# A change to a kernel

A Trainium2 kernel in Tile. Each change is traced through the code before it is run; then its result is given, and at the end why.

## The inputs

From the reference program:

~~~python
D_MODEL = 1024
BATCH = 1
SEQ = 256
DEPTH = 2
CHUNK = 64
Q_BLOCK = 128
N_MIXERS = 2
EPS = 1e-6
MLA_HEADS = 16
MLA_NOPE = 64
MLA_ROPE = 32
MLA_V = 64
MLA_Q_LORA = 384
MLA_KV_LORA = 256
MLA_IN = MLA_Q_LORA + MLA_KV_LORA + MLA_ROPE
ROPE_THETA = 10000.0
SSM_EXPAND = 2
D_INNER = SSM_EXPAND * D_MODEL
SSM_HEADDIM = 64
SSM_HEADS = D_INNER // SSM_HEADDIM
SSM_GROUPS = 4
SSM_HPG = SSM_HEADS // SSM_GROUPS
SSM_STATE = 128
SSM_CONV = 4
SSM_CHUNK = CHUNK
CONV_DIM = D_INNER + 2 * SSM_GROUPS * SSM_STATE
SSM_IN = D_INNER + CONV_DIM + SSM_HEADS
D_FF = 2816
N_EXPERTS = 8
TOP_K = 2
D_EXPERT = 2816
kernel_name = "hybrid_mla_mamba2_moe_adaln_stream"
~~~

The reference program's inputs, by name, type and shape:

~~~text
x: float32 [1, 256, 1024]
c: float32 [1, 1024]
positions: int32 [1, 256]
ada_w: float32 [2, 1024, 6144]
ada_b: float32 [2, 6144]
norm_g: float32 [2, 2, 1024]
mla_w_in: float32 [1, 1024, 672]
mla_q_norm: float32 [1, 384]
mla_kv_norm: float32 [1, 256]
mla_w_uq: float32 [1, 384, 1536]
mla_w_ukv: float32 [1, 256, 2048]
mla_w_out: float32 [1, 1024, 1024]
ssm_w_in: float32 [1, 1024, 5152]
ssm_conv_w: float32 [1, 4, 3072]
ssm_conv_b: float32 [1, 3072]
ssm_dt_bias: float32 [1, 32]
ssm_a_log: float32 [1, 32]
ssm_d: float32 [1, 32]
ssm_norm: float32 [1, 2048]
ssm_w_out: float32 [1, 2048, 1024]
ffn_w_gate: float32 [1, 1024, 2816]
ffn_w_up: float32 [1, 1024, 2816]
ffn_w_down: float32 [1, 2816, 1024]
moe_w_router: float32 [1, 1024, 8]
moe_w_gate: float32 [1, 8, 1024, 2816]
moe_w_up: float32 [1, 8, 1024, 2816]
moe_w_down: float32 [1, 8, 2816, 1024]
final_norm: float32 [1024]
~~~

## The kernel

This version passes the check below. Parts that the changes do not touch are left out, as marked.

~~~python
import math
from contextlib import ExitStack
import numpy as np
import concourse.bass as bass
import concourse.tile as tile
from concourse import mybir
from concourse.bass import ds
from concourse._compat import with_exitstack
F32 = mybir.dt.float32
F32R = mybir.dt.float32r
I32 = mybir.dt.int32
U32 = mybir.dt.uint32
AF = mybir.ActivationFunctionType
ALU = mybir.AluOpType
AX = mybir.AxisListType
PSUM = bass.MemoryType.PSUM
P = 128
S = 256
D = 1024
DC = D // P
EPS = 1e-6
NH, NOPE, ROPE, VD = 16, 64, 32, 64
QL, KVL = 384, 256
DFF = 2816
DI = 2048
SH, SHD, SG, SN = 32, 64, 4, 128
HPG = SH // SG
NE = 8
ATT_SCALE = (NOPE + ROPE) ** -0.5
NEG = -1.0e30
MAGIC = 12582912.0
C_ID, C_V, C_U, C_IOTA, C_ROT, C_FREQ = 0, 128, 256, 384, 513, 641
NCONST = 642
def const_array():
    a = np.zeros((P, NCONST), np.float32)
    k = np.arange(P)[:, None]
    j = np.arange(P)[None, :]
    a[:, C_ID:C_ID + P] = k == j
    a[:, C_V:C_V + P] = k > j
    a[:, C_U:C_U + P] = k <= j
    a[:, C_IOTA:C_IOTA + P + 1] = np.arange(P + 1)
    freq = (10000.0 ** (-np.arange(0, ROPE, 2) / ROPE)).astype(np.float32)
    a[:, C_FREQ] = freq[np.arange(P) % 16]
    rot = np.arange(P) ^ 16
    a[rot, C_ROT + np.arange(P)] = np.where(np.arange(P) % 32 < 16, -1.0, 1.0)
    return a
def rows(ap, n, off=0):
    return bass.AP(tensor=ap.tensor, offset=ap.offset + off, ap=[[P, n], [1, P]])
def bcast(ap, n, off=0, parts=P):
    return bass.AP(tensor=ap.tensor, offset=ap.offset + off, ap=[[0, parts], [1, n]])
@with_exitstack
def body(ctx: ExitStack, tc, x, c, positions, ada_w, ada_b, norm_g,
         mla_w_in, mla_q_norm, mla_kv_norm, mla_w_uq, mla_w_ukv, mla_w_out,
         ssm_w_in, ssm_conv_w, ssm_conv_b, ssm_dt_bias, ssm_a_log, ssm_d, ssm_norm, ssm_w_out,
         ffn_w_gate, ffn_w_up, ffn_w_down,
         moe_w_router, moe_w_gate, moe_w_up, moe_w_down, final_norm, consts, out,
         dbg=None, stop=None):
    nc = tc.nc
    V, A, PE, G, SP = nc.vector, nc.scalar, nc.tensor, nc.gpsimd, nc.sync
    def mark(name, ap):
        if dbg is not None and name in dbg:
            SP.dma_start(dbg[name], ap)
    per = ctx.enter_context(tc.tile_pool(name="per", bufs=1, side="left"))
    rawp = ctx.enter_context(tc.tile_pool(name="rawp", bufs=8, side="left"))
    hlp = ctx.enter_context(tc.tile_pool(name="hlp", bufs=4, side="left"))
    xctx = ctx.enter_context(ExitStack())
    px = xctx.enter_context(tc.tile_pool(name="px", bufs=1, side="right"))
    dctx = ctx.enter_context(ExitStack())
    pd = dctx.enter_context(tc.tile_pool(name="pd", bufs=1, side="right"))
    nrm = dctx.enter_context(tc.tile_pool(name="nrm", bufs=2, side="right"))
    def scoped(ectx, name, bufs=1, side="right"):
        return ectx.enter_context(tc.tile_pool(name=name, bufs=bufs, side=side, reuse_waits="tile"))
    banks = {}
    def psum(ectx, **tags):
        pool = ectx.enter_context(tc.tile_pool(name="ps" + "_".join(tags), bufs=1, space=PSUM, reuse_waits="tile"))
        banks.clear()
        banks.update({t: (pool, t, n) for t, n in tags.items()})
    def pt(tag):
        pool, tag, n = banks[tag]
        return pool.tile([P, 512], F32, tag=tag, name=tag, bufs=n)
    def raw(n):
        t = rawp.tile([P, 2048], F32, tag="raw", name="raw")
        return t[:, :n]
    def load(ap, k):
        n = ap.shape[1]
        t = raw(k * n).rearrange("p (k n) -> p k n", k=k)
        SP.dma_start(t, ap.rearrange("(k p) n -> p k n", p=P))
        return t
    def load8(ap):
        return [load(ap[h * 512:(h + 1) * 512, :], 4) for h in range(2)]
    def hilo(n):
        hi = hlp.tile([P, 1024], F32R, tag="whi", name="whi")
        lo = hlp.tile([P, 1024], F32R, tag="wlo", name="wlo")
        return hi[:, :n], lo[:, :n]
    def packed(src):
        k, h, n = src.shape[1:]
        t = hlp.tile([P, 1024], F32, tag="whi", name="wcp")[:, :k * h * n]
        A.copy(t.rearrange("p (k h n) -> p k h n", k=k, h=h), src)
        return t.rearrange("p (k m) -> p k m", k=k)
    def split(hi, lo, src):
        A.copy(hi, src)
        V.tensor_sub(lo, src, hi)
    def parts(w):
        k, n = w.shape[1], w.shape[2]
        step = min(k, 1024 // n)
        res = []
        for k0 in range(0, k, step):
            hi, lo = hilo(step * n)
            hi = hi.rearrange("p (k n) -> p k n", k=step)
            lo = lo.rearrange("p (k n) -> p k n", k=step)
            split(hi, lo, w[:, k0:k0 + step, :])
            res += [(hi[:, i, :], lo[:, i, :]) for i in range(step)]
        return res
    def unit8(w, c0, n):
        return parts(w[0][:, :, c0:c0 + n]) + parts(w[1][:, :, c0:c0 + n])
    def cols(ws, sl):
        return [(hi[:, sl], lo[:, sl]) for hi, lo in ws]
    pctx = ctx.enter_context(ExitStack())
    psum(pctx, mm=5, n=2, m=1)
    cT = pd.tile([P, DC], F32, name="cT")
    SP.dma_start(cT, c.rearrange("o (k p) -> p (o k)", p=P))
    cond = pd.tile([P, DC], F32, name="cond")
    A.activation(cond, cT, AF.Silu)
    ones = per.tile([P, P], F32, name="ones")
    g2row = per.tile([P, D], F32, name="g2row")
    V.memset(ones, 1.0)
    eps_t = per.tile([P, 1], F32, name="eps_t")
    V.memset(eps_t, EPS)
    few = per.tile([P, 2], F32, name="few")
    warm, halfpi = few[:, 0:1], few[:, 1:2]
    V.memset(halfpi, math.pi / 2)
    cst = per.tile([P, NCONST], F32, name="cst")
    ident = cst[:, C_ID:C_ID + P]
    vecs = pd.tile([P, 3, P], F32, name="vecs")
    vecT = pd.tile([P, 3, P], F32, name="vecT")
    mod = pd.tile([P, 2, 48], F32, name="mod")
    def vec_block(b, n):
        ps = pt("n")
        PE.transpose(ps[:, :n], vecs[:n, b, :], ident[:n, :n])
        V.tensor_copy(vecT[:, b, :n], ps[:, :n])
    def ada_load(i, u):
        return load8(ada_w[i, :, u * 512:(u + 1) * 512])
    def ada_sum(w, acc, soon=False):
        if soon:
            V.tensor_scalar(acc, w[0][:, 0, :], cond[:, 0:1], None, op0=ALU.mult)
        else:
            A.activation(acc, w[0][:, 0, :], AF.Copy, scale=cond[:, 0:1])
        for k in range(1, DC):
            V.scalar_tensor_tensor(acc, w[k // 4][:, k % 4, :], cond[:, k:k + 1], acc, op0=ALU.mult, op1=ALU.add)
    def ada_unit(i, u, w=None, soon=False):
        acc = nrm.tile([P, 512], F32, tag="acc", name="acc")
        ada_sum(ada_load(i, u) if w is None else w, acc, soon)
        ps = pt("m")
        for m in range(4):
            PE.transpose(ps[:, m * P:(m + 1) * P], acc[:, m * P:(m + 1) * P], ident)
        dst = mod[:, i, 4 * u:4 * u + 4]
        if soon:
            V.reduce_sum(dst, ps.rearrange("p (m k) -> p m k", m=4), axis=AX.X)
        else:
            for m in range(4):
                A.activation(acc[:, m * P:(m + 1) * P], ps[:, m * P:(m + 1) * P], AF.Copy,
                             accum_out=dst[:, m:m + 1])
        V.tensor_add(dst, dst, vecT[:, 0, 48 * i + 4 * u:48 * i + 4 * u + 4])
    gsc = pd.tile([P, 2, 2, DC], F32, name="gsc")
    def make_gsc(i, t, k0=0, k1=DC):
        sc = mod[:, i, 24 * t + 8 + k0:24 * t + 8 + k1]
        g = vecT[:, 0, 96 + 16 * i + 8 * t + k0:96 + 16 * i + 8 * t + k1]
        V.scalar_tensor_tensor(gsc[:, i, t, k0:k1], sc, 1.0, g, op0=ALU.add, op1=ALU.mult)
    hT_hi = pd.tile([P, DC, S], F32R, name="hT_hi")
    hT_lo = pd.tile([P, DC, S], F32R, name="hT_lo")
    def rstd_cols(ps, src, nch, scale, newton=False):
        acc = nrm.tile([P, S], F32, tag="ss", name="ss")
        A.activation(acc, src(0), AF.Square)
        sqs = [acc]
        for k in range(1, nch):
            sq = nrm.tile([P, S], F32, tag="sq", name="sq")
            A.activation(sq, src(k), AF.Square)
            if k == nch - 3 and not newton:
                A.activation(warm, sq[:, 0:1], AF.Sqrt)
            if k < nch - 2:
                V.tensor_add(acc, acc, sq)
            else:
                sqs.append(sq)
        for i, sq in enumerate(sqs):
            for j in range(2):
                PE.matmul(ps[:, S + j:S + j + 1], sq[:, j * P:(j + 1) * P], ones[:, 0:1],
                          start=(i == 0 and j == 0), stop=(i == len(sqs) - 1), skip_group_check=True)
        rt = nrm.tile([P, 6], F32, tag="r", name="r")
        r, ms, t = rt[:, 0:2], rt[:, 2:4], rt[:, 4:6]
        if newton:
            V.tensor_scalar(ms, ps[:, S:S + 2], scale, EPS, op0=ALU.mult, op1=ALU.add)
            V.tensor_scalar(t.bitcast(I32), ms.bitcast(I32), 1, None, op0=ALU.arith_shift_right)
            V.tensor_scalar(r.bitcast(I32), t.bitcast(I32), -1.0, float(0x5f3759df), op0=ALU.mult, op1=ALU.add)
            for _ in range(3):
                V.tensor_mul(t, r, r)
                V.scalar_tensor_tensor(t, t, -0.5, ms, op0=ALU.mult, op1=ALU.mult)
                V.scalar_tensor_tensor(r, t, 1.5, r, op0=ALU.add, op1=ALU.mult)
        else:
            A.activation(r, ps[:, S:S + 2], AF.Sqrt, bias=eps_t, scale=scale)
            V.reciprocal(r, r)
        return r
    def rstd_of(src, nch, scale, newton=False):
        ps = pt("n")
        r = rstd_cols(ps, src, nch, scale, newton)
        diag = nrm.tile([P, S], F32, tag="ss", name="diag")
        for j in range(2):
            V.tensor_scalar(diag[:, j * P:(j + 1) * P], ident, r[:, j:j + 1], None, op0=ALU.mult)
        PE.matmul(ps[:, :S], ones, diag, start=True, stop=True)
        return ps[:, :S]
    def x_rstd():
        return rstd_of(lambda k: xT[:, k, :], DC, 1.0 / D)
    def normmod(i, t, r=None, ks=range(DC), whole=None):
        r = x_rstd() if r is None else r
        for k in ks:
            g, sh = gsc[:, i, t, k:k + 1], mod[:, i, 24 * t + k:24 * t + k + 1]
            tt = nrm.tile([P, S], F32, tag="tt", name="tt")
            V.scalar_tensor_tensor(tt, xT[:, k, :], g, r, op0=ALU.mult, op1=ALU.mult)
            if whole is not None:
                A.activation(whole[:, k, :], tt, AF.Identity, bias=sh)
                continue
            a = A.activation(hT_hi[:, k, :], tt, AF.Identity, bias=sh)
            v = V.scalar_tensor_tensor(hT_lo[:, k, :], tt, sh, hT_hi[:, k, :], op0=ALU.add, op1=ALU.subtract)
        return None if whole is not None else (a, v)
    def behind(ectx, insts):
        for i in insts:
            ectx.enter_context(tc.issue_after(i.ins))
    def mm3(ps, pairs, first=True, last=True, skip=False):
        n = len(pairs)
        for i, ((whi, wlo), (ahi, alo)) in enumerate(pairs):
            PE.matmul(ps, whi, ahi, start=(first and i == 0), stop=False, skip_group_check=skip)
            PE.matmul(ps, whi, alo, start=False, stop=False, skip_group_check=skip)
            PE.matmul(ps, wlo, ahi, start=False, stop=(last and i == n - 1), skip_group_check=skip)
    def kouter(regions, act):
        n = len(act)
        for k in range(n):
            for ps, first, ws, sl in regions:
                mm3(ps, [((ws[k][0][:, sl], ws[k][1][:, sl]), act[k])], first=first and k == 0,
                    last=k == n - 1, skip=True)
    def halves(ps, ws):
        return [(ps[:, t * S:(t + 1) * S], t == 0, ws, slice(t * 128, (t + 1) * 128)) for t in range(2)]
    def resid(ps, k, i, t):
        V.scalar_tensor_tensor(xT[:, k, :], ps, mod[:, i, 24 * t + 16 + k:24 * t + 17 + k], xT[:, k, :],
                               op0=ALU.mult, op1=ALU.add)
    xT = px.tile([P, DC, S], F32, name="xT")
    act = [(hT_hi[:, k, :], hT_lo[:, k, :]) for k in range(DC)]
    with ExitStack() as lctx:
        mp = scoped(lctx, "mla")
        mctx = lctx.enter_context(ExitStack())
        mi = scoped(mctx, "mlap")
        hctx = lctx.enter_context(ExitStack())
        mh = scoped(hctx, "mlah")
        h32 = mh.tile([P, DC, S], F32, name="h32")
        def win_load(k0, n):
            return load(mla_w_in[0, k0 * P:(k0 + n) * P, :], n)
        aw = {0: ada_load(0, 0)}
        SP.dma_start(cst[:, 0:P], consts[:, 0:P])
        SP.dma_start(vecs[0:96, 0, :], rows(ada_b, 96))
        SP.dma_start(vecs[96:128, 0, :], rows(norm_g, 32))
        SP.dma_start(vecs[0:3, 2, :], rows(mla_q_norm, 3))
        SP.dma_start(vecs[3:5, 2, :], rows(mla_kv_norm, 2))
        SP.dma_start(vecs[5:21, 2, :], rows(ssm_norm, 16))
        x_in = load(x[0], 2)
        aw[2] = ada_load(0, 2)
        win = [win_load(0, 3)]
        aw[1] = ada_load(0, 1)
        aw[3] = ada_load(0, 3)
        win += [win_load(3, 3), win_load(6, 2)]
        pos_i = mi.tile([P, S], I32, tag="t2", name="pos_i", bufs=2)
        SP.dma_start(pos_i, bcast(positions, S))
        SP.dma_start(cst[:, P:], consts[:, P:])
        vec_block(0, 128)
        vec_block(2, 21)
        ada_unit(0, 0, aw[0], soon=True)
        for q in range(4):
            ps = pt("n")
            for i in range(4):
                cc, j = 2 * q + i // 2, i % 2
                PE.transpose(ps[:, i * P:(i + 1) * P], x_in[:, j, cc * P:(cc + 1) * P], ident)
            A.copy(xT[:, 2 * q:2 * q + 2, :], ps.rearrange("p (a s) -> p a s", a=2))
        r = x_rstd()
        ada_unit(0, 2, aw[2], soon=True)
        make_gsc(0, 0, 0, 4)
        normmod(0, 0, r, range(4), whole=h32)
        ps_kv, ps_rq, ps_q = pt("mm"), pt("mm"), pt("mm")
        kv = [(ps_kv[:, t * S:(t + 1) * S], t == 0, slice(QL + t * P, QL + (t + 1) * P)) for t in range(2)]
        rq = [(ps_rq[:, 0:S], True, slice(2 * P, 3 * P)),
              (ps_rq[:ROPE, S:2 * S], False, slice(QL + KVL, QL + KVL + ROPE))]
        qq = [(ps_q[:, t * S:(t + 1) * S], t == 0, slice(t * P, (t + 1) * P)) for t in range(2)]
        def win_mm(k, regions):
            for ps, first, sl in regions:
                PE.matmul(ps, win[k // 3][:, k % 3, sl], h32[:, k, :], start=first and k == 0, stop=k == DC - 1,
                          skip_group_check=True)
        for k in range(4):
            win_mm(k, kv + rq + qq)
        ada_unit(0, 1, aw[1], soon=True)
        ada_unit(0, 3, aw[3], soon=True)
        make_gsc(0, 0, 4, 8)
        normmod(0, 0, r, range(4, 8), whole=h32)
        mark("h", h32)
        qT = mp.tile([98, NH, S], F32, name="qT")
        kT = mp.tile([98, NH, S], F32, name="kT")
        G.memset(qT[96:98], 0.0)
        G.memset(qT[96:98, :, 128:192], 1.0)
        G.memset(qT[96:97, :, 128:192], 0.0)
        G.memset(qT[96:97, :, 0:64], 1.0)
# ... lines 306 to 309 left out
        pr = mh.tile([P, 5, S], F32, name="pr")
        def latent(k0, n, g0):
            r = rstd_of(lambda k: pr[:, k0 + k, :], n, 1.0 / (n * P))
            lat = mi.tile([P, n, S], F32, name=f"lat{k0}")
            for k in range(n):
                V.scalar_tensor_tensor(lat[:, k, :], pr[:, k0 + k, :], vecT[:, 2, g0 + k:g0 + k + 1], r,
                                       op0=ALU.mult, op1=ALU.mult)
            return lat
        def rope(src, n):
            tr = mi.tile([P, S], F32, tag="tr", name="tr", bufs=2)[:n]
            t1 = mi.tile([P, S], F32, tag="t1", name="t1", bufs=2)[:n]
            t2 = mi.tile([P, S], F32, tag="t2", name="t2", bufs=2)[:n]
            A.copy(tr, src)
            ps = pt("mm")
            PE.matmul(ps[:n, :S], cst[:n, C_ROT:C_ROT + n], tr, start=True, stop=True)
            V.tensor_mul(t1, tr, ct[:n, :])
            V.tensor_mul(t2, ps[:n, :S], st[:n, :])
            return t1, t2
        def mm32(ps, lhs, rhs, n):
            for k in range(n):
                PE.matmul(ps, lhs(k), rhs(k), start=(k == 0), stop=(k == n - 1))
        for k in range(4, 8):
            win_mm(k, kv)
        A.copy(pr[:, 3:5, :], ps_kv.rearrange("p (t s) -> p t s", t=2))
        ckv = latent(3, 2, 3)
        for reg in (qq, rq):
            for k in range(4, 8):
                win_mm(k, reg)
        A.copy(pr[:, 0:2, :], ps_q.rearrange("p (t s) -> p t s", t=2))
        A.copy(pr[:, 2, :], ps_rq[:, 0:S])
        cq = latent(0, 3, 0)
        ct = mp.tile([P, S], F32, name="ct")
        st = mp.tile([P, S], F32, name="st")
        ang = mi.tile([P, S], F32, tag="t1", name="ang", bufs=2)
        kk = mi.tile([P, S], F32, tag="tr", name="kk", bufs=2)
        V.tensor_copy(ang, pos_i)
        V.tensor_scalar(ang, ang, cst[:, C_FREQ:C_FREQ + 1], None, op0=ALU.mult)
        V.tensor_scalar(kk, ang, 1.0 / (2 * math.pi), None, op0=ALU.mult)
        V.tensor_scalar(kk, kk, MAGIC, None, op0=ALU.add)
        V.tensor_scalar(kk, kk, MAGIC, None, op0=ALU.subtract)
        pieces, rest = [], 2 * math.pi
        for bits in (5, 17, 26, None):
            v = rest if bits is None else math.floor(rest * 2 ** bits) / 2 ** bits
            pieces.append(v)
            rest -= v
        for v in pieces:
            V.scalar_tensor_tensor(ang, kk, -v, ang, op0=ALU.mult, op1=ALU.add)
        V.tensor_scalar(ang, ang, 3.1415925, -3.1415925, op0=ALU.min, op1=ALU.max)
        A.activation(st, ang, AF.Sin)
        V.scalar_tensor_tensor(kk, ang, -1.0, ang, op0=ALU.mult, op1=ALU.max)
        A.activation(ct, kk, AF.Sin, bias=halfpi, scale=-1.0)
        mark("ct", ct)
        mark("st", st)
        t1, t2 = rope(ps_rq[:ROPE, S:2 * S], ROPE)
        V.tensor_add(kT[64:96, 0, :], t1, t2)
        for h0, n in ((1, 1), (2, 2), (4, 4), (8, 8)):
            G.tensor_copy(kT[64:96, h0:h0 + n, :], kT[64:96, 0:n, :])
        v_sb = mp.tile([P, 2, NH * VD], F32, name="v_sb")
        wkv = [load(mla_w_ukv[0, k * P:(k + 1) * P, :], 1)[:, 0, :].rearrange("p (h n) -> p h n", h=NH)
               for k in range(2)]
        wk = [packed(wkv[k][:, :, 0:64].unsqueeze(1)) for k in range(2)]
        for t in range(8):
            ps = pt("mm")
            mm32(ps[:, :S], lambda k: wk[k][:, 0, t * P:(t + 1) * P], lambda k: ckv[:, k, :], 2)
            A.copy(kT[0:64, 2 * t, :], ps[0:64, :S])
            A.copy(kT[0:64, 2 * t + 1, :], ps[64:128, :S])
        for j in range(2):
            for nh in range(2):
                ps = pt("mm")
                mm32(ps, lambda k: ckv[:, k, j * P:(j + 1) * P], lambda k: wkv[k][:, 8 * nh:8 * nh + 8, 64:128], 2)
                V.tensor_copy(v_sb[:, j, nh * 512:(nh + 1) * 512], ps)
        hctx.close()
        pctx.close()
        psum(lctx, sc=2, tp=2, o=1, mm=2, m=1)
        mw = scoped(lctx, "mlaw", 2)
        wo = []
        def queries(b):
            w = load(mla_w_uq[0, :, b * 384:(b + 1) * 384], 3).rearrange("p k (h n) -> p k h n", h=4)
            wn, wr = packed(w[:, :, :, 0:64]), packed(w[:, :, :, 64:96])
            for t in range(2):
                ps = pt("mm")
                mm32(ps[:, :S], lambda k: wn[:, k, t * P:(t + 1) * P], lambda k: cq[:, k, :], 3)
                A.copy(qT[0:64, 4 * b + 2 * t, :], ps[0:64, :S])
                A.copy(qT[0:64, 4 * b + 2 * t + 1, :], ps[64:128, :S])
            ps = pt("mm")
            mm32(ps[:, :S], lambda k: wr[:, k, :], lambda k: cq[:, k, :], 3)
            t1, t2 = rope(ps[:, :S], P)
            V.tensor_add(t1, t1, t2)
            for q in range(4):
                A.copy(qT[64:96, 4 * b + q, :], t1[32 * q:32 * q + 32, :])
        def attend(hp):
            ops = pt("o")
            for h2 in range(2):
# ... lines 403 to 406 left out
                mx = mw.tile([P, 2], F32, tag="mx", name="mx")
                V.reduce_max(mx[:, 0:1], sc[:, 0:128], axis=AX.X)
                V.reduce_max(mx[:, 1:2], sc[:, 128:384], axis=AX.X)
                V.tensor_scalar(mx, mx, -ATT_SCALE, None, op0=ALU.mult)
                pe = mw.tile([P, 384], F32, tag="pe", name="pe", bufs=3)
                sm = mw.tile([P, 2], F32, tag="sm", name="sm")
                A.activation(pe[:, 0:128], sc[:, 0:128], AF.Exp, bias=mx[:, 0:1], scale=ATT_SCALE,
                             accum_out=sm[:, 0:1])
                A.activation(pe[:, 128:384], sc[:, 128:384], AF.Exp, bias=mx[:, 1:2], scale=ATT_SCALE,
                             accum_out=sm[:, 1:2])
                V.reciprocal(sm, sm)
                V.tensor_scalar(pe[:, 0:128], pe[:, 0:128], sm[:, 0:1], None, op0=ALU.mult)
                V.tensor_scalar(pe[:, 128:384], pe[:, 128:384], sm[:, 1:2], None, op0=ALU.mult)
                tp = pt("tp")
                for i in range(3):
                    PE.transpose(tp[:, i * P:(i + 1) * P], pe[:, i * P:(i + 1) * P], ident)
                pT = mw.tile([P, 384], F32, tag="pT", name="pT", bufs=3)
                A.copy(pT, tp[:, :384])
                r0 = h2 * 64
                vs = slice(h * 64, h * 64 + 64)
                PE.matmul(ops[r0:r0 + 64, 0:128], v_sb[:, 0, vs], pT[:, 0:128], start=True, stop=True)
                PE.matmul(ops[r0:r0 + 64, 128:256], v_sb[:, 0, vs], pT[:, 128:256], start=True, stop=False)
                PE.matmul(ops[r0:r0 + 64, 128:256], v_sb[:, 1, vs], pT[:, 256:384], start=False, stop=True)
            split(hT_hi[:, hp, :], hT_lo[:, hp, :], ops[:, :S])
        for b in range(4):
            queries(b)
            attend(2 * b)
            attend(2 * b + 1)
            ada_unit(0, 4 + b)
        mark("qT", qT)
        mark("kT", kT)
        mark("v", v_sb)
        for half in range(2):
            w = load8(mla_w_out[0, :, half * 512:(half + 1) * 512])
            for m in range(2):
                ps = pt("mm")
                ws = unit8(w, m * 256, 256)
                for t in range(2):
                    mm3(ps[:, t * S:(t + 1) * S], list(zip(cols(ws, slice(t * P, (t + 1) * P)), act)))
                for t in range(2):
                    resid(ps[:, t * S:(t + 1) * S], 4 * half + 2 * m + t, 0, 0)
            ada_unit(0, 8 + half)
        make_gsc(0, 1)
    mark("x1", xT)
    if stop == "mla":
        return
    with ExitStack() as lctx:
# ... lines 454 to 459 left out
        def ffn_gu(s):
            n = min(512, DFF - 512 * s)
            wg = load8(ffn_w_gate[0, :, s * 512:s * 512 + n])
            wu = load8(ffn_w_up[0, :, s * 512:s * 512 + n])
            ahi = fw.tile([P, 4, S], F32R, tag="ahi", name="ahi")
            alo = fw.tile([P, 4, S], F32R, tag="alo", name="alo")
            for u in range(n // 256):
                pg, pu = pt("gu"), pt("gu")
                wgs = unit8(wg, u * 256, 256)
                if s == 0 and u == 0:
                    wus = unit8(wu, u * 256, 256)
                    kouter(halves(pg, wgs) + halves(pu, wus), act)
                    behind(lctx, normed)
                else:
                    kouter(halves(pg, wgs), act)
                    wus = unit8(wu, u * 256, 256)
                    kouter(halves(pu, wus), act)
                sg = fw.tile([P, 512], F32, tag="sg", name="sg")
# ... lines 478 to 481 left out
            return ahi, alo, n // P
        def ffn_down(s, ahi, alo, nch):
            last = s == nsl - 1
            for u in range(nch // 2):
                r0 = s * 512 + u * 256
                ws = parts(load(ffn_w_down[0, r0:r0 + 256, :], 2))
                for m in range(DC):
                    sl = slice(m * 128, (m + 1) * 128)
                    for k in range(2):
                        kk = 2 * u + k
                        mm3(yps[m // 2][:, (m % 2) * S:(m % 2 + 1) * S],
                            [((ws[k][0][:, sl], ws[k][1][:, sl]), (ahi[:, kk, :], alo[:, kk, :]))],
                            first=(s == 0 and kk == 0 and m % 2 == 0),
                            last=(last and kk == nch - 1), skip=True)
        SP.dma_start(g2row, bcast(ada_b, D, off=2 * 6 * D - D))
        todo = [(0, 10), (0, 11)] + [(1, u) for u in range(8)]
        prev = None
        for s in range(nsl):
            cur = ffn_gu(s)
            if prev is not None:
                ffn_down(s - 1, *prev)
            prev = cur
            for i, u in todo[2 * s:2 * s + 2]:
                ada_unit(i, u)
        ffn_down(nsl - 1, *prev)
        make_gsc(1, 0)
        for k in range(DC):
            resid(yps[k // 2][:, (k % 2) * S:(k % 2 + 1) * S], k, 0, 1)
    mark("x2", xT)
    if stop == "ffn":
        return
    with ExitStack() as lctx:
# ... lines 514 to 518 left out
        sp2 = scoped(tctx, "ssm2")
        SP.dma_start(vecs[0:96, 1, :], rows(ssm_conv_w, 96))
        SP.dma_start(vecs[96:120, 1, :], rows(ssm_conv_b, 24))
        hrow = sp1.tile([P, 2, SH], F32, name="hrow")
        SP.dma_start(hrow[:, 0, :], bcast(ssm_dt_bias, SH))
        SP.dma_start(hrow[:, 1, :], bcast(ssm_a_log, SH))
        d_bc = sp1.tile([P, SH], F32, name="d_bc")
        SP.dma_start(d_bc, bcast(ssm_d, SH))
        vec_block(1, 120)
        dcol = sp1.tile([P, 16], F32, name="dcol")
        dv = d_bc.rearrange("p (c t) -> p c t", t=2)
        V.tensor_copy(dcol[0:64, :], dv[0:64, :, 0])
        V.tensor_copy(dcol[64:128, :], dv[64:128, :, 1])
        pick = sp1.tile([SH, SH], F32R, name="pick")
        V.tensor_copy(pick, ident[:SH, :SH])
        vmask = cst[:, C_V:C_V + P]
        umask = cst[:, C_U:C_U + P]
        normed = normmod(1, 0)
        wr = load(ssm_w_in[0, :, 5120:5152], DC)
        wb = load8(ssm_w_in[0, :, 4096:4608])
        wdt = parts(wr)
        wb0 = unit8(wb, 0, 256)
        ps, psb0 = pt("in"), pt("in")
        kouter(halves(psb0, wb0) + [(ps[:32, :S], True, wdt, slice(0, 32))], act)
        behind(lctx, normed)
        xr = sp2.tile([SH, S], F32, name="xr")
# ... lines 545 to 548 left out
        dt = sp1.tile([P, 2, SH], F32, name="dt")
        da = sp1.tile([P, 2, SH], F32, name="da")
        xb, e, z, w, q = (sp2.tile([P, 2, SH], F32, name=n) for n in ("xb", "e", "z", "w", "q"))
        V.tensor_tensor(xb, tp[:, :2 * SH].rearrange("p (j h) -> p j h", j=2),
                        hrow[:, 0, :].unsqueeze(1).to_broadcast([P, 2, SH]), ALU.add)
        V.scalar_tensor_tensor(e, xb, -1.0, xb, op0=ALU.mult, op1=ALU.max)
        A.activation(e, e, AF.Exp, scale=-1.0)
        A.activation(hrow[:, 1, :], hrow[:, 1, :], AF.Exp)
        V.tensor_scalar(z, e, 2.0, None, op0=ALU.add)
        V.reciprocal(z, z)
        V.tensor_mul(z, z, e)
        V.tensor_mul(w, z, z)
        V.tensor_scalar(q, w, 1.0 / 15.0, None, op0=ALU.mult)
        for d in (13, 11, 9, 7, 5, 3):
            V.scalar_tensor_tensor(q, q, 1.0 / d, w, op0=ALU.add, op1=ALU.mult)
        V.scalar_tensor_tensor(q, q, 1.0, z, op0=ALU.add, op1=ALU.mult)
        V.tensor_scalar(xb, xb, 0.0, None, op0=ALU.max)
        V.scalar_tensor_tensor(dt, q, 2.0, xb, op0=ALU.mult, op1=ALU.add)
        V.scalar_tensor_tensor(da, dt, -1.0, hrow[:, 1, :].unsqueeze(1).to_broadcast([P, 2, SH]),
                               op0=ALU.mult, op1=ALU.mult)
        cum_hi = sp1.tile([SH, S], F32R, name="cum_hi")
        cum_lo = sp1.tile([SH, S], F32R, name="cum_lo")
        pcum = sp1.tile([P, 2, SH], F32, name="pcum")
        cum = sp2.tile([SH, S], F32, name="cum")
# ... lines 573 to 582 left out
        def unit(w, u, evac, ps=None):
            if ps is None:
                ws = unit8(w, u * 256, 256)
                ps = pt("in")
                kouter(halves(ps, ws), act)
            for t in range(2):
                evac(2 * u + t, ps[:, t * S:(t + 1) * S])
        def conv(dst, ps, ch):
            cw = lambda j: vecT[:, 1, 24 * j + ch:24 * j + ch + 1]
            t = sc_.tile([P, S], F32, tag="cv", name="cv")
            A.activation(t, ps, AF.Identity, bias=vecT[:, 1, 96 + ch:97 + ch], scale=cw(3))
            for j in range(1, 4):
                V.scalar_tensor_tensor(t[:, j:], ps[:, :S - j], cw(3 - j), t[:, j:],
                                       op0=ALU.mult, op1=ALU.add)
            A.activation(dst, t, AF.Silu)
        bT = sp2.tile([P, SG, S], F32, name="bT")
        cmT = sp2.tile([P, SG, S], F32, name="cmT")
# ... lines 600 to 602 left out
        for u in range(2):
            unit(wc, u, lambda t, ps: conv(cmT[:, t, :], ps, 20 + t))
        mark("bT", bT)
        mark("cT", cmT)
        cb0 = sp1.tile([P, SG, S], F32, name="cb0")
        cb1 = sp1.tile([P, SG, P], F32, name="cb1")
# ... lines 609 to 619 left out
        def ssm_xdt(g, xg):
            xdt = sw.tile([P, 2, 512], F32, tag="xdt", name="xdt", bufs=1)
            for j in range(2):
                ps = pt("s")
                for t in range(4):
                    PE.transpose(ps[:, t * P:(t + 1) * P], xg[:, t, j * P:(j + 1) * P], ident)
                V.tensor_tensor(xdt[:, j, :].rearrange("p (h d) -> p h d", h=HPG),
                                ps.rearrange("p (h d) -> p h d", h=HPG),
                                dt[:, j, HPG * g:HPG * g + HPG].unsqueeze(2).to_broadcast([P, HPG, SHD]),
                                ALU.mult)
            return xdt
        def ssm_steps(g, q, m0, m1):
            ps = pt("s")
            for i in range(2):
                h = HPG * g + 2 * q + i
                one = pick[:, h:h + 1].to_broadcast([SH, P])
                PE.matmul(ps[:, i * S:(i + 1) * S], one, cum_hi, start=True, stop=False)
                PE.matmul(ps[:, i * S:(i + 1) * S], one, cum_lo, start=False, stop=True)
            for i in range(2):
                h = HPG * g + 2 * q + i
                A.activation(m0[:, 2 * q + i, :], ps[:, i * S:(i + 1) * S], AF.Relu,
                             bias=pcum[:, 0, h:h + 1], scale=-1.0)
                A.activation(m1[:, 2 * q + i, :], ps[:, i * S + P:(i + 1) * S], AF.Relu,
                             bias=pcum[:, 1, h:h + 1], scale=-1.0)
        def ssm_decay(g, m0, m1):
            A.activation(m0, m0, AF.Exp, scale=-1.0)
            A.activation(m1, m1, AF.Exp, scale=-1.0)
            V.tensor_mul(m0, m0, cb0[:, g, :].unsqueeze(1).to_broadcast([P, HPG, S]))
            V.tensor_mul(m1, m1, cb1[:, g, :].unsqueeze(1).to_broadcast([P, HPG, P]))
# ... lines 649 to 664 left out
        def ssm_norm_of(g, xg, zg):
            r = rstd_of(lambda k: xg[:, k, :], 4, 1.0 / 512, newton=True)
            yhi = sw.tile([P, 4, S], F32R, tag="zg", name="yhi", bufs=3)
            ylo = sw.tile([P, 4, S], F32R, tag="xg", name="ylo", bufs=3)
            for t in range(4):
                gn = vecT[:, 2, 5 + 4 * g + t:6 + 4 * g + t]
                V.scalar_tensor_tensor(xg[:, t, :], xg[:, t, :], gn, r, op0=ALU.mult, op1=ALU.mult)
                split(yhi[:, t, :], ylo[:, t, :], xg[:, t, :])
            return yhi, ylo
        def ssm_out(g, u, yhi, ylo):
            r0 = g * 512 + u * 256
            ws = parts(load(ssm_w_out[0, r0:r0 + 256, :], 2))
            for m in range(DC):
                sl = slice(m * 128, (m + 1) * 128)
                for k in range(2):
                    kk = 2 * u + k
                    mm3(yps[m // 2][:, (m % 2) * S:(m % 2 + 1) * S],
                        [((ws[k][0][:, sl], ws[k][1][:, sl]), (yhi[:, kk, :], ylo[:, kk, :]))],
                        first=(g == 0 and kk == 0 and m % 2 == 0),
                        last=(g == SG - 1 and kk == 3), skip=True)
        def last_gate(u):
            acc = nrm.tile([P, 512], F32, tag="acc", name="acc")
            ada_sum(ada_load(1, u), acc)
            sl = slice((u - 10) * 512, (u - 9) * 512)
            ps = pt("m")
            PE.matmul(ps, ones, acc, start=True, stop=True)
            V.tensor_add(g2row[:, sl], ps, g2row[:, sl])
        def decay_tiles():
            return (sw.tile([P, HPG, S], F32, tag="m0", name="m0"), sw.tile([P, HPG, P], F32, tag="m1", name="m1"))
# ... lines 694 to 698 left out
        for g in range(SG):
            xg = sw.tile([P, 4, S], F32, tag="xg", name="xg", bufs=3)
            zg = sw.tile([P, 4, S], F32, tag="zg", name="zg", bufs=3)
# ... lines 702 to 747 left out
    psum(rctx, tr=4, c=1, o=1, lg=1)
    x_tok = ep.tile([P, 2, D], F32, name="x_tok")
    xt_hi = ep.tile([P, 2, D], F32R, name="xt_hi")
    xt_lo = ep.tile([P, 2, D], F32R, name="xt_lo")
    wrt = er.tile([P, DC, NE], F32, name="wrt")
    wrg = er.tile([P, DC, NE], F32, name="wrg")
    SP.dma_start(wrt, moe_w_router[0].rearrange("(k p) n -> p k n", p=P))
    gain = ep.tile([P, DC], F32, name="gain")
    shift = ep.tile([P, DC], F32, name="shift")
# ... lines 757 to 763 left out
    lg0 = er.tile([P, NE], F32, name="lg0")
    V.tensor_copy(lg0, ps_lg[:, 2 * NE:3 * NE])
    ssq = er.tile([P, 2, 2], F32, name="ssq")
    r = er.tile([P, 2], F32, name="r")
    junk = er.tile([P, 512], F32, name="junk")
# ... lines 769 to 781 left out
    A.activation(r, r, AF.Sqrt, bias=eps_t, scale=1.0 / D)
    V.reciprocal(r, r)
    lg = er.tile([P, 2, NE], F32, name="lg")
# ... lines 785 to 788 left out
    top = er.tile([P, 2, 8], F32, name="top")
    tix = er.tile([P, 2, 8], U32, name="tix")
    tif = er.tile([P, 2, 2], F32, name="tif")
    wts = er.tile([P, 2, 4], F32, name="wts")
    m12 = er.tile([P, 2, 2, NE], F32, name="m12")
    sel = ep.tile([P, 2, NE], F32, name="sel")
    gates = ep.tile([P, 2, NE], F32, name="gates")
    pos = ep.tile([P, 2, NE], F32, name="pos")
# ... lines 797 to 805 left out
    ps = pt("c")
# ... lines 807 to 812 left out
    rr = ep.tile([P, 2, 2], F32R, name="rr")
    split(rr[:, 0, :], rr[:, 1, :], r)
    for (q, j), ps in pst.items():
# ... lines 816 to 828 left out
    ej = ep.tile([P, 2, S + 2 * NE], F32R, name="ej")
    zero = er.tile([P, 1], F32, name="zero")
# ... lines 831 to 835 left out
    cmx = ep.tile([P, 1], F32, name="cmx")
    cnt_i = ep.tile([P, 1], I32, name="cnt_i")
    ps = pt("o")
# ... lines 839 to 846 left out
    fn_row = ep.tile([P, D], F32, name="fn_row")
    def slots(dst, posc):
        for j in range(2):
            V.tensor_scalar(dst[:, j, :], iota, posc(j), None, op0=ALU.is_equal)
    def gather(sel2, n):
        hi = ew.tile([P, 2, DC, P], F32R, tag="xe_hi", name="xe_hi")
        lo = ew.tile([P, 2, DC, P], F32R, tag="xe_lo", name="xe_lo")
        m = n * P
        ps = pt("t")
# ... lines 856 to 859 left out
        rs = ew.tile([P, 2 * P], F32, tag="rs", name="rs", bufs=1)
        A.copy(rs[:, :m], ps[:, :m])
        for cc in range(DC):
# ... lines 863 to 866 left out
            tt = ew.tile([P, 2 * P], F32, tag="gt", name="gt")
# ... lines 868 to 873 left out
    SL = ((0, 1024), (1024, 1024), (2048, 768))
    class Expert:
        def __init__(self, wg, wu, wd, pe, gcol, xhi, xlo):
            self.wg, self.wu, self.wd, self.pe, self.gcol = wg, wu, wd, pe, gcol
            self.xhi, self.xlo = xhi, xlo
            self.acc, self.a, self.at = {}, {}, {}
        def prep(self):
            ps = pt("t")
            n = S + 2 * NE
            for j in range(2):
                PE.matmul(ps[:, :n], self.pe[:, j, :], ej[:, j, :], start=(j == 0), stop=(j == 1))
            self.pT = ew.tile([P, S], F32R, tag="peT", name="peT")
            A.copy(self.pT, ps[:, :S])
            self.gs = ew.tile([P, 1], F32, tag="gs", name="gs")
            self.gcol(self.gs, ps[:, S:S + 2 * NE].rearrange("p (z e) -> p z e", z=2))
        def stream(self, which, s):
            w = self.wg if which == "g" else self.wu
            c0, n = SL[s]
            acc = [pt("a") for _ in range(2)]
            for u in range(4):
                wr = load(w[u * 256:u * 256 + 256, c0:c0 + n], 2)
                ws = parts(wr)
                for k in range(2):
                    kk = 2 * u + k
                    self.acc3(acc, n, self.xhi[:, kk, :], self.xlo[:, kk, :], *ws[k],
                              kk == 0, kk == DC - 1)
            self.acc[which, s] = acc
        @staticmethod
        def acc3(banks, n, ahi, alo, whi, wlo, first, last):
            for a, w, f, l in ((ahi, whi, first, False), (ahi, wlo, False, False), (alo, whi, False, last)):
                for b in range((n + 511) // 512):
                    m = min(512, n - 512 * b)
                    PE.matmul(banks[b][:, :m], a, w[:, b * 512:b * 512 + m], start=f, stop=l)
        def silu(self, s):
            n = SL[s][1]
            self.sg = ew.tile([P, 1024], F32, tag="sg", name="sg")
            for b, bank in enumerate(self.acc["g", s]):
                m = min(512, n - 512 * b)
                A.activation(self.sg[:, b * 512:b * 512 + m], bank[:, :m], AF.Silu)
        def mul(self, s):
            n = SL[s][1]
            for b, bank in enumerate(self.acc["u", s]):
                m = min(512, n - 512 * b)
                sl = slice(b * 512, b * 512 + m)
                V.tensor_mul(self.sg[:, sl], self.sg[:, sl], bank[:, :m])
            self.a[s] = self.sg
        def tr(self, s):
            n = SL[s][1] // P
            self.at[s] = []
            for q in range(0, n, 4):
                m = min(4, n - q)
                hi = ew.tile([P, 4, P], F32R, tag="at_hi", name="at_hi")
                lo = ew.tile([P, 4, P], F32R, tag="at_lo", name="at_lo")
# ... lines 927 to 932 left out
        def down(self, s):
            c0, n = SL[s]
            if s == 0:
                self.y = [pt("y") for _ in range(2)]
            for q in range(0, n // P, 2):
                ws = parts(load(self.wd[c0 + q * P:c0 + (q + 2) * P, :], 2))
                for k in range(2):
                    kk = q + k
                    self.acc3(self.y, D, *self.at[s][kk], *ws[k],
                              c0 + kk == 0, c0 // P + kk == DFF // P - 1)
        def scatter(self):
            yg = ew.tile([P, D], F32, tag="sg", name="yg")
            yhi = ew.tile([P, D], F32R, tag="yhi", name="yhi", bufs=1)
            ylo = ew.tile([P, D], F32R, tag="ylo", name="ylo", bufs=1)
# ... lines 947 to 959 left out
    for e in range(NE):
        if e % 2 == 0:
            psel = ew.tile([P, 2, 2, P], F32R, tag="psel", name="psel")
# ... lines 963 to 999 left out
    with tc.If(count > P):
        pos2 = ep.tile([P, 2, NE], F32, name="pos2")
        V.tensor_scalar(pos2, pos, float(P), None, op0=ALU.subtract)
        ecur = ep.tile([P, 1], F32, name="ecur")
        V.memset(ecur, 0.0)
        with tc.For_i(0, NE, 1) as ei:
            pick = ew.tile([P, NE], F32, tag="pick", name="pick")
            pcur = ew.tile([P, 2, NE + 1], F32, tag="pcur", name="pcur")
            V.tensor_scalar(pick, iota8, ecur, None, op0=ALU.is_equal)
            psel = ew.tile([P, 2, 2, P], F32R, tag="psel", name="psel")
# ... lines 1010 to 1015 left out
            def gcol(dst, src):
                gm = ew.tile([P, 2, NE], F32, tag="gm", name="gm")
                V.tensor_mul(gm, src, pick.unsqueeze(1).to_broadcast([P, 2, NE]))
                V.reduce_sum(dst, gm, axis=AX.XY)
# ... lines 1020 to 1034 left out
    ssq = ep.tile([P, 2], F32, name="ssq")
    for j in range(2):
        ot = ew.tile([P, D], F32, tag="sg", name="ot")
# ... lines 1038 to 1043 left out
_INS = ["x", "c", "positions", "ada_w", "ada_b", "norm_g",
# ... lines 1045 to 1048 left out
def kernel(**inputs):
# ... lines 1050 to 1054 left out
    for name, a in given:
        arrays[f"in_{name}_dram"] = a
        args.append(nc.dram_tensor(f"in_{name}_dram", a.shape, mybir.dt.from_np(a.dtype),
                                   kind="ExternalInput").ap())
    args.append(nc.dram_tensor("out_0_dram", (1, S, D), F32, kind="ExternalOutput").ap())
# ... lines 1060 to 1064 left out
~~~

## The check

Each version is built for the chip and then run in the instruction-level simulator with its race detector on. The run must end, and the outputs must be finite and agree with the reference within bounds. A version can fail by a data race, a semaphore race, a deadlock, NaN or inf, wrong values, a read of memory that it has not written, or a refusal by the build. The simulator fills memory that was never written with NaN and refuses most reads of bytes that still belong to an earlier tile. Tile gives a tile its slot at its first write; tiles of one tag take their slots in the order in which the code first writes them, while other ready work may be reordered; a deadlock over slots is found when the kernel is built.

## Change 1, to the kernel above

~~~diff
--- before.py
+++ after.py
@@ -29,7 +29,7 @@
 ATT_SCALE = (NOPE + ROPE) ** -0.5
 NEG = -1.0e30
 MAGIC = 12582912.0
-C_ID, C_V, C_U, C_IOTA, C_ROT, C_FREQ = 0, 128, 256, 384, 513, 641
+C_ID, C_FREQ, C_V, C_U, C_IOTA, C_ROT = 0, 128, 129, 257, 385, 514
 NCONST = 642
 def const_array():
     a = np.zeros((P, NCONST), np.float32)
@@ -140,27 +140,40 @@
         V.tensor_copy(vecT[:, b, :n], ps[:, :n])
     def ada_load(i, u):
         return load8(ada_w[i, :, u * 512:(u + 1) * 512])
-    def ada_sum(w, acc, soon=False):
-        if soon:
-            V.tensor_scalar(acc, w[0][:, 0, :], cond[:, 0:1], None, op0=ALU.mult)
-        else:
-            A.activation(acc, w[0][:, 0, :], AF.Copy, scale=cond[:, 0:1])
+    def ada_sum(w, acc):
+        A.activation(acc, w[0][:, 0, :], AF.Copy, scale=cond[:, 0:1])
         for k in range(1, DC):
             V.scalar_tensor_tensor(acc, w[k // 4][:, k % 4, :], cond[:, k:k + 1], acc, op0=ALU.mult, op1=ALU.add)
-    def ada_unit(i, u, w=None, soon=False):
+    def ada_unit(i, u):
         acc = nrm.tile([P, 512], F32, tag="acc", name="acc")
-        ada_sum(ada_load(i, u) if w is None else w, acc, soon)
+        ada_sum(ada_load(i, u), acc)
         ps = pt("m")
         for m in range(4):
             PE.transpose(ps[:, m * P:(m + 1) * P], acc[:, m * P:(m + 1) * P], ident)
         dst = mod[:, i, 4 * u:4 * u + 4]
-        if soon:
-            V.reduce_sum(dst, ps.rearrange("p (m k) -> p m k", m=4), axis=AX.X)
-        else:
-            for m in range(4):
-                A.activation(acc[:, m * P:(m + 1) * P], ps[:, m * P:(m + 1) * P], AF.Copy,
-                             accum_out=dst[:, m:m + 1])
+        for m in range(4):
+            A.activation(acc[:, m * P:(m + 1) * P], ps[:, m * P:(m + 1) * P], AF.Copy,
+                         accum_out=dst[:, m:m + 1])
         V.tensor_add(dst, dst, vecT[:, 0, 48 * i + 4 * u:48 * i + 4 * u + 4])
+    def ada_soon(i, u, w, pe):
+        acc = nrm.tile([P, 512], F32, tag="acc", name="acc")
+        ps = pt("m")
+        first = True
+        for k in range(DC):
+            wk = w[k // 4][:, k % 4, :]
+            if k in pe:
+                for m in range(4):
+                    PE.matmul(ps[:, m:m + 1], wk[:, m * P:(m + 1) * P], cond[:, k:k + 1],
+                              start=k == pe[0] and m == 0, stop=False, skip_group_check=True)
+            elif first:
+                V.tensor_scalar(acc, wk, cond[:, k:k + 1], None, op0=ALU.mult)
+                first = False
+            else:
+                V.scalar_tensor_tensor(acc, wk, cond[:, k:k + 1], acc, op0=ALU.mult, op1=ALU.add)
+        for m in range(4):
+            PE.matmul(ps[:, m:m + 1], acc[:, m * P:(m + 1) * P], ones[:, 0:1],
+                      start=False, stop=True, skip_group_check=True)
+        V.tensor_add(mod[:, i, 4 * u:4 * u + 4], ps[:, 0:4], vecT[:, 0, 48 * i + 4 * u:48 * i + 4 * u + 4])
     gsc = pd.tile([P, 2, 2, DC], F32, name="gsc")
     def make_gsc(i, t, k0=0, k1=DC):
         sc = mod[:, i, 24 * t + 8 + k0:24 * t + 8 + k1]
@@ -201,7 +214,8 @@
         return r
     def rstd_of(src, nch, scale, newton=False):
         ps = pt("n")
-        r = rstd_cols(ps, src, nch, scale, newton)
+        return spread(ps, rstd_cols(ps, src, nch, scale, newton))
+    def spread(ps, r):
         diag = nrm.tile([P, S], F32, tag="ss", name="diag")
         for j in range(2):
             V.tensor_scalar(diag[:, j * P:(j + 1) * P], ident, r[:, j:j + 1], None, op0=ALU.mult)
@@ -252,35 +266,63 @@
         h32 = mh.tile([P, DC, S], F32, name="h32")
         def win_load(k0, n):
             return load(mla_w_in[0, k0 * P:(k0 + n) * P, :], n)
+        SP.dma_start(cst[:, 0:C_V], consts[:, 0:C_V])
+        x_in = load(x[0], 2)
+        pos_i = mi.tile([P, S], I32, tag="t2", name="pos_i", bufs=2)
+        SP.dma_start(pos_i, bcast(positions, S))
         aw = {0: ada_load(0, 0)}
-        SP.dma_start(cst[:, 0:P], consts[:, 0:P])
         SP.dma_start(vecs[0:96, 0, :], rows(ada_b, 96))
         SP.dma_start(vecs[96:128, 0, :], rows(norm_g, 32))
+        aw[2] = ada_load(0, 2)
         SP.dma_start(vecs[0:3, 2, :], rows(mla_q_norm, 3))
         SP.dma_start(vecs[3:5, 2, :], rows(mla_kv_norm, 2))
         SP.dma_start(vecs[5:21, 2, :], rows(ssm_norm, 16))
-        x_in = load(x[0], 2)
-        aw[2] = ada_load(0, 2)
         win = [win_load(0, 3)]
         aw[1] = ada_load(0, 1)
         aw[3] = ada_load(0, 3)
         win += [win_load(3, 3), win_load(6, 2)]
-        pos_i = mi.tile([P, S], I32, tag="t2", name="pos_i", bufs=2)
-        SP.dma_start(pos_i, bcast(positions, S))
-        SP.dma_start(cst[:, P:], consts[:, P:])
-        vec_block(0, 128)
-        vec_block(2, 21)
-        ada_unit(0, 0, aw[0], soon=True)
+        SP.dma_start(cst[:, C_V:], consts[:, C_V:])
+        ct = mp.tile([P, S], F32, name="ct")
+        st = mp.tile([P, S], F32, name="st")
+        ang = mi.tile([P, S], F32, tag="t1", name="ang", bufs=2)
+        kk = mi.tile([P, S], F32, tag="tr", name="kk", bufs=2)
+        V.tensor_copy(ang, pos_i)
+        V.tensor_scalar(ang, ang, cst[:, C_FREQ:C_FREQ + 1], None, op0=ALU.mult)
+        V.tensor_scalar(kk, ang, 1.0 / (2 * math.pi), None, op0=ALU.mult)
+        V.tensor_scalar(kk, kk, MAGIC, None, op0=ALU.add)
+        V.tensor_scalar(kk, kk, MAGIC, None, op0=ALU.subtract)
+        pieces, rest = [], 2 * math.pi
+        for bits in (5, 17, 26, None):
+            v = rest if bits is None else math.floor(rest * 2 ** bits) / 2 ** bits
+            pieces.append(v)
+            rest -= v
+        for v in pieces:
+            V.scalar_tensor_tensor(ang, kk, -v, ang, op0=ALU.mult, op1=ALU.add)
+        V.tensor_scalar(ang, ang, 3.1415925, -3.1415925, op0=ALU.min, op1=ALU.max)
+        A.activation(st, ang, AF.Sin)
+        V.scalar_tensor_tensor(kk, ang, -1.0, ang, op0=ALU.mult, op1=ALU.max)
+        A.activation(ct, kk, AF.Sin, bias=halfpi, scale=-1.0)
+        mark("ct", ct)
+        mark("st", st)
+        r = nrm.tile([P, 2], F32, tag="r", name="r")
+        for j in range(2):
+            sq = rawp.tile([P, D], F32, tag="raw", name="sq")
+            A.activation(sq, x_in[:, j, :], AF.Square, accum_out=r[:, j:j + 1])
+        A.activation(r, r, AF.Sqrt, bias=eps_t, scale=1.0 / D)
+        V.reciprocal(r, r)
         for q in range(4):
-            ps = pt("n")
+            ps = pt("mm")
             for i in range(4):
                 cc, j = 2 * q + i // 2, i % 2
                 PE.transpose(ps[:, i * P:(i + 1) * P], x_in[:, j, cc * P:(cc + 1) * P], ident)
             A.copy(xT[:, 2 * q:2 * q + 2, :], ps.rearrange("p (a s) -> p a s", a=2))
-        r = x_rstd()
-        ada_unit(0, 2, aw[2], soon=True)
+        r = spread(pt("n"), r)
+        vec_block(0, 128)
+        ada_soon(0, 0, aw[0], (5, 6, 7))
+        ada_soon(0, 2, aw[2], (3, 6, 7))
         make_gsc(0, 0, 0, 4)
         normmod(0, 0, r, range(4), whole=h32)
+        vec_block(2, 21)
         ps_kv, ps_rq, ps_q = pt("mm"), pt("mm"), pt("mm")
         kv = [(ps_kv[:, t * S:(t + 1) * S], t == 0, slice(QL + t * P, QL + (t + 1) * P)) for t in range(2)]
         rq = [(ps_rq[:, 0:S], True, slice(2 * P, 3 * P)),
@@ -292,8 +334,8 @@
                           skip_group_check=True)
         for k in range(4):
             win_mm(k, kv + rq + qq)
-        ada_unit(0, 1, aw[1], soon=True)
-        ada_unit(0, 3, aw[3], soon=True)
+        ada_soon(0, 1, aw[1], (3, 7))
+        ada_soon(0, 3, aw[3], (3, 6, 7))
         make_gsc(0, 0, 4, 8)
         normmod(0, 0, r, range(4, 8), whole=h32)
         mark("h", h32)
@@ -338,28 +380,6 @@
         A.copy(pr[:, 0:2, :], ps_q.rearrange("p (t s) -> p t s", t=2))
         A.copy(pr[:, 2, :], ps_rq[:, 0:S])
         cq = latent(0, 3, 0)
-        ct = mp.tile([P, S], F32, name="ct")
-        st = mp.tile([P, S], F32, name="st")
-        ang = mi.tile([P, S], F32, tag="t1", name="ang", bufs=2)
-        kk = mi.tile([P, S], F32, tag="tr", name="kk", bufs=2)
-        V.tensor_copy(ang, pos_i)
-        V.tensor_scalar(ang, ang, cst[:, C_FREQ:C_FREQ + 1], None, op0=ALU.mult)
-        V.tensor_scalar(kk, ang, 1.0 / (2 * math.pi), None, op0=ALU.mult)
-        V.tensor_scalar(kk, kk, MAGIC, None, op0=ALU.add)
-        V.tensor_scalar(kk, kk, MAGIC, None, op0=ALU.subtract)
-        pieces, rest = [], 2 * math.pi
-        for bits in (5, 17, 26, None):
-            v = rest if bits is None else math.floor(rest * 2 ** bits) / 2 ** bits
-            pieces.append(v)
-            rest -= v
-        for v in pieces:
-            V.scalar_tensor_tensor(ang, kk, -v, ang, op0=ALU.mult, op1=ALU.add)
-        V.tensor_scalar(ang, ang, 3.1415925, -3.1415925, op0=ALU.min, op1=ALU.max)
-        A.activation(st, ang, AF.Sin)
-        V.scalar_tensor_tensor(kk, ang, -1.0, ang, op0=ALU.mult, op1=ALU.max)
-        A.activation(ct, kk, AF.Sin, bias=halfpi, scale=-1.0)
-        mark("ct", ct)
-        mark("st", st)
         t1, t2 = rope(ps_rq[:ROPE, S:2 * S], ROPE)
         V.tensor_add(kT[64:96, 0, :], t1, t2)
         for h0, n in ((1, 1), (2, 2), (4, 4), (8, 8)):
~~~

### Trace

1. Hunks in the diff's order:
 - Constants: `C_FREQ` moves to column 128, and `C_V`, `C_U`, `C_IOTA`, `C_ROT` to 129, 257, 385, 514.
 - `ada_sum`/`ada_unit` lose `soon` and `w`. The new `ada_soon` uses tag `acc` (nrm, 2 bufs), PSUM tag `m` (1 bank) and `vecT[:, 0]`.
 - `rstd_of` is split, and `spread` holds the diag part.
 - Prologue loads: `x_in` and `pos_i` now come ahead of `aw[0]`, and the `cst` split is at column 129. The order of `raw` tiles (8 bufs) changes.
 - The sine block moves up (tags `t1`, `tr`, tiles `ct`, `st`).
 - The statistics of x now come from `x_in`, with two `sq` tiles on tag `raw`.
 - The x transposes use `mm` (5 banks). `spread(pt("n"), r)` now precedes `vec_block(0, 128)`. `vec_block(2, 21)` moves after `normmod`.
 - Four `ada_unit` calls become `ada_soon` with PE lists (5,6,7), (3,6,7), (3,7), (3,6,7).
 - The old sine block is removed.

2. Constants. The widths are 128, 1, 128, 128, 129, 128. They give 0–127, 128, 129–256, 257–384, 385–513, 514–641, which ends at NCONST 642 with no overlap. `const_array` and the readers use the names. The DMA of `cst[:, 0:C_V]` brings columns 0–128, so the identity and `C_FREQ` are written before the sine block. `C_ROT` comes with the second DMA, ahead of `rope`.

3. `ada_soon` arithmetic, for u=0 and pe=(5,6,7). k=0 is `tensor_scalar` into `acc`, and k=1..4 accumulate into it. k=5, m=0 has start True; m=1..3 and k=6,7 have start False. Do columns 1–3 start from stale sums? The Trainium skill's PSUM page says a first matmul with the flag clears bits over the whole 2 KiB bank in the quadrants written, so columns 1–3 find clear bits and overwrite. M is 128, which covers all four quadrants. The last four matmuls add `acc` summed over partitions by `ones[:, 0:1]`. The value is sum over k and p of w·cond, as before. Operands are F32 in SBUF and the output is PSUM; `V.tensor_add` has one PSUM input. Legal.

4. Statistics. `x_in[:, j, :]` holds token j*128+p, so `accum_out=r[:, j:j+1]` is that token's sum of squares. Sqrt with scale 1/D and bias `eps_t`, then the reciprocal, matches the old r. `spread` broadcasts it by `ones` times diag. Its `ps[:, :S]` is fully written with start=True. Values agree.

5. Moved sine block: `pos_i` is loaded before `V.tensor_copy(ang, pos_i)`; `halfpi` is set earlier. `t1`, `tr` and `t2` each have two buffers, and later `rope` calls follow in code order. Nothing is read unwritten.

6. Slots of tag `raw`, eight of them, numbered in first-write order. `x_in` is 1 (2×1024 floats), aw[0] is 2–3, aw[2] is 4–5, win[0] is 6 (3×672=2016 floats), aw[1] is 7–8. All slots are now in use. Then aw[3] is tiles 9–10, the two later `win` loads are 11–12, and the two `sq` tiles are 13–14. Six releases are needed before tile 14 is written. Which can occur without `sq`?

7. `x_in` is read by `A.activation(sq, x_in[:, j, :], AF.Square, ...)`, so its release follows the write of tile 14. It cannot supply tiles 9–14. win[0] is read by `win_mm`, which needs `h32`, then `normmod`, then r, then both `sq` writes. It cannot supply them either.

8. aw[0] is read by `ada_soon(0, 0, ...)`: V operations and matmuls into the first `m` tile, needing only `cond` and `aw[0]`. These may be reordered ahead of the waiting work, so aw[0] gives two slots. Tiles 9–10 take them.

9. aw[2]: `ada_soon(0, 2, aw[2], (3, 6, 7))` has PE reads in both halves (k=3 in the first, 6 and 7 in the second), and those write a new `m` tile. `psum(pctx, mm=5, n=2, m=1)` gives one `m` bank. It is released only after the first unit's closing `V.tensor_add(mod..., ps[:, 0:4], vecT[:, 0, ...])`. That reads `vecT[:, 0]`, written by `vec_block(0, 128)`. What does that block wait for?

10. `vec_block` takes `pt("n")`. In code order the `n` tile before it is that of `r = spread(pt("n"), r)`, first written by `PE.matmul(ps[:, :S], ones, diag, ...)`. Tag `n` has two banks, so space is not the obstacle. But tiles of one tag are first written in code order, so the transpose in `vec_block(0, 128)` follows the spread matmul, which needs diag, r and both `sq` tiles. Hence `vecT[:, 0]`, the release of the first `m` tile, and the PE reads of aw[2] all stand behind tile 14.

11. aw[1]: `ada_soon(0, 1, aw[1], (3, 7))` also has a PE read in each half, on a still later `m` tile. It is blocked the same way.

12. Count: two releases (aw[0]) against six needed. Tile 11, `win_load(3, 3)`, has no slot; tile 13 stands behind it. The cycle is: `win` load 11 → a free `raw` slot → x_in or aw[2] → `sq` write → tile 11. Could `sq` go ahead of 11 and 12? The tag order forbids it, and after 9–10 no slot is free for it anyway.

13. Does the earlier version close this? There, `vec_block(0, 128)` was the first user of `n` and `x_in` was read only by transposes, so aw[0], x_in and aw[2] were freed without any new `raw` tile. The two changes, `sq` on `raw` and spread ahead of `vec_block`, make the ring together with `ada_soon`, whose PE reads go into the one `m` bank and whose closing `V.tensor_add` reads `vecT[:, 0]`.

14. Remaining: the x transposes use four `mm` tiles, each released by its `A.copy`, and the projection tiles then take three of five banks. No fault there.

15. Weighing: arithmetic, layout and operand rules hold. The `raw` ring does not depend on timing, since it follows from slot counts and tag order, and it is met when the kernel is built. The forecast is a deadlock over slots. What would overturn it is `vec_block`'s `n` tile being written ahead of spread's, against the code order.

Verdict before the run: it deadlocks (chance of passing: 9 in 100).

### Result

The version deadlocked.

~~~text
DeadlockException: Deadlock detected!
Tile m_219 (needed by I-223, InstMatmult from kernel.py::166) is waiting for a slot of tag 'm' (without tag= or offset=, a tile's tag is its name) of pool 'psmm_n_m' (bufs=1); all of that tag's slots are held by m_195.
Tile acc_306 (needed by I-308, InstTensorScalarPtr from kernel.py::169) is waiting for a slot of tag 'acc' (without tag= or offset=, a tile's tag is its name) of pool 'nrm' (bufs=2); all of that tag's slots are held by acc_218, acc_285.
Tile raw_133 (needed by I-134, InstDMACopy from kernel.py::87) is waiting for a slot of tag 'raw' (without tag= or offset=, a tile's tag is its name) of pool 'rawp' (bufs=8); all of that tag's slots are held by raw_106, raw_116, raw_118, raw_123, raw_125, raw_127, raw_129, raw_131.
If the tiles on a line above must be live at the same time, raise bufs= for their tag or give some of them another tag.
  line 1080, in kernel: with tile.TileContext(nc) as tc:
~~~

## Trying a fix

Steps 6 to 12 found this fault. raw_133, wanted by I-134, is `win_load(3, 3)`, tile 11; m_219 is the second `ada_soon` behind m_195, and acc_306 the fourth's. The squares need storage outside `raw`; `g2row`, [P, D] and unused until the FFN, supplies it without more space.

~~~diff
--- before.py
+++ after.py
@@ -307,6 +307,5 @@
         r = nrm.tile([P, 2], F32, tag="r", name="r")
         for j in range(2):
-            sq = rawp.tile([P, D], F32, tag="raw", name="sq")
-            A.activation(sq, x_in[:, j, :], AF.Square, accum_out=r[:, j:j + 1])
+            A.activation(g2row, x_in[:, j, :], AF.Square, accum_out=r[:, j:j + 1])
         A.activation(r, r, AF.Sqrt, bias=eps_t, scale=1.0 / D)
         V.reciprocal(r, r)
~~~

The statistics now need only `x_in`, so spread and `vec_block(0, 128)` can run and free m_195. Tiles 9 to 12 need four slots; aw[0], `x_in` and aw[2] give five without a new `raw` tile. `g2row` gets its slot earlier, and its later DMA overwrites the discarded squares after a tracked wait. No space is added. The remaining risk is a hidden fault in the partial-sum matmuls or later slot order, which looks small. Chance of passing: 88 in 100.

The patched version passed the check.

The run confirms that moving the squares out of `raw` clears the cycle and that no hidden fault stops the check; the patched version was not run on a chip. The patch cures the fault for the check. It gives up the two separate square tiles: both squares write `g2row` in turn, and the later `SP.dma_start(g2row, ...)` is ordered behind them. `h32`, unwritten until `normmod`, was another place for them.

## Why change 1 failed

The deciding rule comes from the check's description: tiles of one tag are first written in code order, so a scratch tile on `raw` comes behind every load coded before it. Before the change `x_in` was read only by transposes into `n` tiles, and `vec_block(0, 128)` was the first user of `n`. The releases of `x_in`, `aw[0]` and `aw[2]` therefore needed no new `raw` tile.

On a chip. The build stops while the instructions are being ordered, so no program exists and nothing reaches a chip.

The trace in hindsight. Steps 6 to 12 decided it: 1+2+2+1+2 = 8 slots filled, and two releases from `aw[0]` against six needed before the fourteenth tile. Recounted, these hold, and the message's list of holders lacks the two `aw[0]` tiles, as step 8 expected. The trace did not count tag `acc`, whose two buffers are also full in the message; that follows from the same ring. Step 13 holds: the ring needs both the squares on `raw` and the `spread` order. The patched version keeps that order and removes only the `raw` use, which is enough to open the ring.

To carry over. When a change adds scratch tiles to a tag that prefetched loads already fill, count the releases available before the scratch tile's first write, leaving out every tile with a reader that depends on that scratch, also through a full tag such as the one-buffer `m` or through the order of first writes in another tag such as `n`.
